# A change to a kernel

A Trainium2 kernel in raw Bass. Each change is traced through the code before it is run; then its result is given, and at the end why.

## The inputs

From the reference program:

~~~python
D_MODEL = 1024
BATCH = 1
SEQ = 256
DEPTH = 1
D_MIX = D_MODEL
D_CONV = D_MIX // 2
CONV_GROUPS = 8
CONV_GROUP_DIM = D_CONV // CONV_GROUPS
CONV_WIDTH = 3
GDN_HEADS = 4
GDN_HEAD_DIM = (D_MIX - D_CONV) // GDN_HEADS
GDN_WIDTH = GDN_HEADS * GDN_HEAD_DIM
GDN_CONV_WIDTH = 4
GDN_CHUNK = 64
D_FF = 2816
NORM_EPS = 1e-6
D_IN_PROJ = 3 * D_CONV + 4 * GDN_WIDTH + 2 * GDN_HEADS
CONV_DIM = 1024
CONV_KERNEL = 31
N_HEADS = 8
QK_NOPE_DIM = 128
QK_ROPE_DIM = 64
V_HEAD_DIM = 128
Q_LORA_RANK = 384
KV_LORA_RANK = 256
ROPE_THETA = 10000.0
Q_BLOCK = 128
D_FF_2 = 4 * D_MODEL
N_BRANCHES = 2
EPS = 1e-6
IN_WIDTHS = (2 * CONV_DIM, Q_LORA_RANK, KV_LORA_RANK, QK_ROPE_DIM, N_BRANCHES * D_MODEL)
IN_DIM = sum(IN_WIDTHS)
IN_SPLIT = tuple(int(v) for v in np.cumsum(IN_WIDTHS)[:-1])
_drawn_inputs = setup_inputs
def setup_inputs(seed=0):
    out = dict(first_inputs(seed))
    for name, value in second_inputs(seed + 1).items():
        if name != "x":
            out[name + "_2"] = value
    return out
def setup_inputs(seed=0):
    import zlib
    import numpy as np
    out = dict(_drawn_inputs(seed))
    spreads = {}
    factors = {'gdn_A_log': 3.783,
     'gdn_dt_bias': 8.0,
     'gdn_out_norm': 3.848,
     'ffn2_norm': 3.378,
     'b_ada_2': 3.886,
     'g_pre_mix_2': 7.503,
     'g_post_mix_2': 8.0,
     'g_pre_mlp_2': 8.0,
     'g_post_mlp_2': 8.0,
     'conv_b_2': 52.902,
     'conv_norm_g_2': 7.974,
     'conv_norm_b_2': 64.0,
     'q_norm_g_2': 8.0,
     'kv_norm_g_2': 8.0}
    for name, (base, spread) in spreads.items():
        noise = np.random.default_rng([zlib.crc32(name.encode()), seed]).standard_normal(out[name].shape)
        drawn = base * np.exp(spread * noise) if base else spread * noise
        out[name] = __import__('jax').numpy.asarray(drawn.astype(out[name].dtype))
    for name, factor in factors.items():
        out[name] = (out[name] * factor).astype(out[name].dtype)
    return out
~~~

## The kernel

This version passes the check below. Parts that the changes do not touch are left out, as marked.

~~~python
from contextlib import ExitStack
import numpy as np
import concourse.bass as bass
from concourse import mybir
F32 = mybir.dt.float32
F32R = mybir.dt.float32r
BF16 = mybir.dt.bfloat16
I32 = mybir.dt.int32
ACT = mybir.ActivationFunctionType
ALU = mybir.AluOpType
AX_X = mybir.AxisListType.X
P = 128
T = 256
D = 1024
KT = D // P
EPS = 1e-6
D_FF = 2816
FF_STEPS = D_FF // 256
D_CONV = 512
HEADS = 4
DH = 128
CH = 128
UNITS = HEADS * (T // CH)
LEVELS = 7
# ... lines 25 to 27 left out
NH = 8
NOPE = 128
ROPE = 64
Q_LAT = 384
KV_LAT = 256
D_MLP = 4096
# ... lines 34 to 54 stand in the diff
                      (0, "ffn2_norm", 8), (0, "final_norm", 8), (0, "conv_short_w", 12), (0, "gdn_conv_w", 48),
                      (1, "g_pre_mix_2", 8), (1, "g_post_mix_2", 8), (1, "g_pre_mlp_2", 8), (1, "g_post_mlp_2", 8),
                      (1, "conv_b_2", 8), (1, "conv_norm_g_2", 8), (1, "conv_norm_b_2", 8), (1, "q_norm_g_2", 3),
                      (1, "kv_norm_g_2", 2), (1, "c_2", 8), (1, "b_ada_2", 48)):
    VECS[_name] = (_g, _rows[_g])
    _rows[_g] += _n
_rows[2] = _rows[3] = 124
STAGE_ROWS = tuple(_rows)
def constants():
# ... lines 64 to 69 left out
    swap = np.zeros((P, P))
# ... lines 71 to 101 left out
    restart = np.ones((8, T))
# ... lines 103 to 114 left out
    def ffn(name):
        plan.extend([(name + "_gate", 0), (name + "_up", 0)])
        for k in range(1, FF_STEPS):
            plan.extend([(name + "_gate", k), (name + "_up", k), (name + "_down", k - 1)])
        plan.append((name + "_down", FF_STEPS - 1))
# ... lines 120 to 157 left out
PLAN = slab_plan()
# ... lines 159 to 165 left out
    phase, step = PLAN[s]
# ... lines 167 to 179 left out
        self.engine, self.semaphore, self.n = engine, semaphore, 0
# ... lines 181 to 183 left out
    def sync(self):
        self.engine.wait_ge(self.semaphore, self.n)
def slab_floats(s):
    phase, step = PLAN[s]
# ... lines 188 to 192 left out
def two_blocks(nc, a):
    with ExitStack() as ctx:
        def sem(name):
            return ctx.enter_context(nc.semaphore(name))
        def sb(name, shape, dt=F32, where=ctx):
            return where.enter_context(nc.sbuf_tensor(name, shape, dt))
        con = sb("con", [P, N_CONST])
        raw = sb("raw", [P, SLOTS, SLAB])
        wh = sb("wh", [P, SLOTS, SLAB], F32R)
        wl = sb("wl", [P, SLOTS, SLAB], F32R)
        resid = sb("resid", [P, KT, T])
# ... lines 204 to 210 stand in the diff
        rstd = sb("rstd", [P, T])
        std = sb("std", [P, T])
        zero = sb("zero", [1, 512], BF16)
        fh = sb("fh", [P, 2, T], F32R)
# ... lines 215 to 221 stand in the diff
        with ExitStack() as first:
            work1 = sb("work1", [P, 17600], where=first)
# ... lines 224 to 230 stand in the diff
            return con[0:rows, C[name]:C[name] + width]
        ident, ones = const("ident", P), const("ones", P)
        eps = const("eps", 1)
        def col(name, t, rows=P):
# ... lines 235 to 241 left out
        def spread(ap, n):
            return ap.unsqueeze(1).to_broadcast([ap.shape[0], n, ap.shape[1]])
# ... lines 244 to 250 left out
        def tiles(ap, n):
            return ap.rearrange("p (n t) -> p n t", n=n)
# ... lines 253 to 255 left out
        t_mat, tt_mat, x_mat = (w_qkvp[:, n * 1024:(n + 1) * 1024] for n in range(3))
# ... lines 257 to 285 left out
        qn = tiles(w_qn, KT)
# ... lines 287 to 293 left out
        kr_raw = w2(T)
        kr = w2(T)
        cosines = w2(T)
        sines = w2(T)
        stage = tiles(lt_mat[:, 0:512], 4)
# ... lines 299 to 308 left out
        def S(name):
            name = SHARED.get(name, (name, 0))[0]
            if name not in named:
                named[name] = sem("s_" + name)
            return named[name]
        def at(name, count):
            return S(name), count + SHARED.get(name, (name, 0))[1]
        slot_loaded = [sem(f"slot{i}_loaded") for i in range(SLOTS)]
# ... lines 317 to 323 left out
        rows = {n: w.rearrange("(k p) n -> p k n", p=P) for n, w in dram.items()}
# ... lines 325 to 329 left out
        def _(sp):
# ... lines 331 to 333 left out
            def free(s):
                if not isinstance(s, int) or s >= SLOTS:
                    sp.wait_ge(low_done, s - SLOTS + 1)
            def wide(s, slot_of, w, c0):
                free(s)
                sp.dma_start(slot(slot_of, KT), rows[w][:, :, bass.ds(c0, 256)]).then_inc(slot_loaded[slot_of % SLOTS], 16)
# ... lines 340 to 349 stand in the diff
                    wide(s + 1, s + 1, w_in, D_FF + 256 * k)
                    deep(s + 2, s + 2, w_out, k - 1)
                with sp.Fori(0, FF_STEPS - start) as i:
                    s = s0 + 3 * start - 1
# ... lines 354 to 359 stand in the diff
            ffn("ffn1", "ffn1_w_in", "ffn1_w_out", 2)
            for n, c0 in enumerate(MIX_COL):
                s = FIRST["mix"] + n
                if n == MIX_AB:
                    free(s)
                    dst = raw[:, s % SLOTS, 0:KT * P].rearrange("p (k m) -> p k m", k=KT)
                    for m, c in ((0, 3584), (32, 3588)):
                        sp.dma_start(dst[:, :, m:m + HEADS], rows["w_mix_in"][:, :, c:c + HEADS])\
# ... lines 368 to 380 stand in the diff
            free(s + 2)
            for m, c, n in ((0, gq + 512, 128), (128, gq + 640, ROPE), (192, gq + 640, ROPE)):
                sp.dma_start(slot(s + 2, KT)[:, :, m:m + n], rows["w_in_2"][:, :, c:c + n])\
                    .then_inc(slot_loaded[(s + 2) % SLOTS], 16)
            uq = rows["w_uq_2"].rearrange("p k (h c) -> p k h c", c=NOPE + ROPE)
            for n in range(3):
                s = FIRST["uq"] + n
                free(s)
                for k in range(3):
                    dst = slot(s, 3)[:, k, :]
                    if n < 2:
                        dst, src = dst.rearrange("p (h c) -> p h c", h=4), uq[:, k, 4 * n:4 * n + 4, 0:NOPE]
                    else:
                        dst, src = dst.rearrange("p (h c) -> p h c", h=NH), uq[:, k, :, NOPE:NOPE + ROPE]
                    sp.dma_start(dst, src).then_inc(slot_loaded[s % SLOTS], 16)
            ukv = rows["w_ukv_2"].rearrange("p k (h c) -> p k h c", c=2 * P)
            for n in range(2):
                s = FIRST["ukv"] + n
                free(s)
                for k in range(2):
                    dst = slot(s, 2)[:, k, :].rearrange("p (h c) -> p h c", h=NH)
                    sp.dma_start(dst, ukv[:, k, :, n * P:(n + 1) * P]).then_inc(slot_loaded[s % SLOTS], 16)
# ... lines 403 to 414 left out
            for tk in range(2):
                sp.wait_ge(*at("out_ready", 4 * (tk + 1)))
                sp.dma_start(out_rows[:, tk, :], upad_out[:, tk, :]).then_inc(S("stored"), 16)
            sp.wait_ge(*at("stored", 32))
        @block.gpsimd
        def _(pool):
            ps_ = Steps(pool, s_pstep)
# ... lines 422 to 439 stand in the diff
            pool.wait_ge(*at("glu", 4))
            for k in range(TAPS):
                for t in range(DVE_TILES, KT):
                    dst = conv[:, t, :] if k == 0 else tmp[:, t - DVE_TILES, :]
                    if k == 0:
                        ins = pool.tensor_scalar(dst, upad[:, t, k:k + T], tap(k, t), col("conv_b_2", t), ALU.mult, ALU.add)
                    else:
                        ins = pool.tensor_scalar(dst, upad[:, t, k:k + T], tap(k, t), 0.0, ALU.mult, ALU.add)
                ps_(ins)
                ps_.sync()
                if k:
                    ins = pool.tensor_tensor(conv[:, DVE_TILES:KT, :], conv[:, DVE_TILES:KT, :], tmp, ALU.add)
                    if k == TAPS - 1:
                        ins.then_inc(S("long_conv"), 1)
# ... lines 454 to 457 left out
        def _(act):
            st = Steps(act, s_astep)
            def cast(s):
                act.wait_ge(slot_loaded[s % SLOTS], landed(s))
                if s >= SLOTS:
                    act.wait_ge(taken, s - SLOTS + 1)
                n = slab_floats(s)
                act.activation(wh[:, s % SLOTS, 0:n], raw[:, s % SLOTS, 0:n], ACT.Copy).then_inc(high_done, 1)
            def cast_in_loop(s, i, per, count):
# ... lines 467 to 477 stand in the diff
                act.activation(dst, src, ACT.Sqrt, scale=1.0 / width, bias=eps[0:dst.shape[0], :]).then_inc(S(n + "_std"), 1)
            def ffn(name):
                s0 = FIRST[name + "_gate"]
                def silu(count):
                    act.wait_ge(*at(name + "_gate", count))
                    act.activation(hid[:, 1, :], hid[:, 0, :], ACT.Silu).then_inc(S(name + "_silu"), 1)
                def round_hidden(count):
                    act.wait_ge(*at(name + "_h", count))
# ... lines 486 to 491 stand in the diff
                    s = s0 + 2
                    cast_in_loop(s + 3, i, 3, 1)
                    silu(i + 2)
                    cast_in_loop(s + 4, i, 3, 1)
                    act.wait_ge(taken, i * 3 + (s + 3))
# ... lines 497 to 503 stand in the diff
                if name == "conv_short_w" or name == "gdn_conv_w":
                    src = src[0].rearrange("k (t p) -> (k t) p", p=P)
                elif name == "final_norm":
                    src = src.rearrange("(t p) -> t p", p=P)
                elif name == "gdn_out_norm":
# ... lines 509 to 533 stand in the diff
            for n in range(6):
                cast(s0 + n + 3)
                act.wait_ge(*at("conv4_done", 2 * (n + 1)))
                act.activation(qkv[:, 2 * n:2 * n + 2, :], qkv[:, 2 * n:2 * n + 2, :], ACT.Silu).then_inc(S("qkv_silu"), 1)
                if n < 4:
                    act.wait_ge(*at("qkv_silu", n + 1))
                    if n == 0:
# ... lines 541 to 547 stand in the diff
            act.wait_ge(*at("ab_one", 1))
            act.activation(small[0:4, 4, :], small[0:4, 3, :], ACT.Ln).then_inc(S("ab_ln"), 1)
            act.activation(beta_row[0:4, :], small[0:4, 5, :], ACT.Sigmoid).then_inc(S("beta"), 1)
            cast(s0 + 7 + 3)
# ... lines 552 to 567 left out
            act.activation(tiles(b_mat, 4)[:, :, 0:CH], g_row[:, :, CH:2 * CH], ACT.Exp).then_inc(S("g_exp"), 1)
# ... lines 569 to 596 left out
            for c in range(2):
                act.wait_ge(*at("o_mm", c + 1))
                act.activation(o_t[:, :, c * CH:(c + 1) * CH], tiles(ps[3 + 2 * c][:, :], 4), ACT.Copy).then_inc(S("o_t"), 1)
# ... lines 600 to 610 left out
            act.wait_ge(*at("ffn2_resid", 4))
            act.activation(kn[:, :, :], resid[:, :, :], ACT.Square).then_inc(S("f_sq"), 1)
            act.wait_ge(*at("x2_scaled", KT))
            act.activation(qn[:, :, :], resid[:, :, :], ACT.Square).then_inc(S("f_sq"), 1)
# ... lines 615 to 761 left out
        def _(dve):
# ... lines 763 to 772 left out
            def norm_in(n, gain):
                for t in range(KT):
                    dve.wait_ge(*at(n + "_xh", t + 1))
                    dve.scalar_tensor_tensor(xl[:, t, :], resid[:, t, :], col(gain, t), xh[:, t, :].bitcast(F32),
                                             ALU.mult, ALU.subtract).then_inc(S(n + "_xl"), 1)
            def inverse(n, dst, src):
                dve.wait_ge(*at(n + "_std", 1))
                dve.reciprocal(dst, src).then_inc(S(n + "_rstd"), 1)
# ... lines 781 to 783 left out
            def ffn(name, n):
                s0 = FIRST[name + "_gate"]
                def gate(s, count):
                    dve.wait_ge(taken, s + 1)
                    scaled(pair(hid[:, 0, :]), ps[4]).then_inc(S(name + "_gate"), 1)
                def up(s, count):
                    dve.wait_ge(taken, s + 1)
                    scaled(pair(hid[:, 2, :]), ps[5]).then_inc(S(name + "_up"), 1)
                def hidden(count):
                    dve.wait_ge(*at(name + "_silu", count))
                    dve.wait_ge(*at(name + "_up", count))
                    dve.tensor_tensor(hid[:, 3, :], hid[:, 1, :], hid[:, 2, :], ALU.mult).then_inc(S(name + "_h"), 1)
                def rest(count):
                    dve.wait_ge(*at(name + "_fh", count))
                    dve.tensor_tensor(fl[:, :, :], pair(hid[:, 3, :]), fh[:, :, :].bitcast(F32), ALU.subtract)\
                        .then_inc(S(name + "_fl"), 1)
                inverse(n, rstd[:, :], std[:, :])
                gate(s0, 1)
                sub(s0 + 3)
                up(s0 + 1, 1)
                sub(s0 + 4)
                hidden(1)
                rest(1)
                with dve.Fori(0, FF_STEPS - 1) as i:
                    s = s0 + 2
                    gate(i * 3 + s, i + 2)
                    sub_in_loop(s + 3, i, 3)
                    up(i * 3 + (s + 1), i + 2)
                    sub_in_loop(s + 4, i, 3)
                    hidden(i + 2)
                    rest(i + 2)
                    sub_in_loop(s + 5, i, 3)
                s = s0 + 3 * FF_STEPS - 1
                dve.wait_ge(taken, s + 1)
                for b in range(4):
                    dve.scalar_tensor_tensor(resid[:, 2 * b:2 * b + 2, :], pair(ps[b][:, :]), 0.5,
                                             resid[:, 2 * b:2 * b + 2, :], ALU.mult, ALU.add).then_inc(S(name + "_resid"), 1)
                sub(s + 3)
            dve.wait_ge(*at("x_turned", 4))
# ... lines 823 to 836 stand in the diff
            inverse("n2", rstd[:, :], std[:, :])
            s0 = FIRST["mix"]
            dve.wait_ge(*at("pads", 2))
            def evac(n, dst):
                dve.wait_ge(taken, s0 + n + 1)
                scaled(dst, ps[4 + n % 2]).then_inc(S("mix_evac"), 1)
                dve.wait_ge(*at("mix_evac", n + 1))
            for n in range(6):
                evac(n, qkvp[:, 2 * n:2 * n + 2, 3:3 + T])
                sub(s0 + n + 3)
                for k in range(4):
                    for t in (2 * n, 2 * n + 1):
                        if k == 0:
                            ins = dve.tensor_scalar(qkv[:, t, :], qkvp[:, t, 0:T], col("gdn_conv_w", t), None, ALU.mult)
                        else:
                            ins = dve.scalar_tensor_tensor(qkv[:, t, :], qkvp[:, t, k:k + T], col("gdn_conv_w", 12 * k + t),
                                                           qkv[:, t, :], ALU.mult, ALU.add)
                        if k == 3:
                            ins.then_inc(S("conv4_done"), 1)
                    if k < 3:
                        st(ins)
                        st.sync()
            dve.wait_ge(taken, s0 + MIX_AB + 1)
# ... lines 860 to 866 stand in the diff
            sub(s0 + MIX_AB + 3)
            dve.wait_ge(*at("ab_exp", 1))
            dve.tensor_scalar(small[0:4, 3, :], small[0:4, 2, :], 1.0, None, ALU.add).then_inc(S("ab_one"), 1)
# ... lines 870 to 888 left out
            dve.tensor_tensor_scan(g_cum[0:4, :], const("restart", T, 4), small[0:4, 4, :], 0.0, ALU.mult, ALU.add)\
# ... lines 890 to 896 left out
            dve.tensor_scalar(small[0:8, 7, :], small[0:8, 7, :], const("qk_scale", 1, 8), None, ALU.mult).then_inc(S("qk_row"), 1)
# ... lines 898 to 936 left out
            for b in range(2):
# ... lines 938 to 940 left out
                ins.then_inc(S("short_out"), 1)
# ... lines 942 to 952 left out
            st(dve.tensor_tensor(tiles(dt_mat, UNITS), tiles(dt_mat, UNITS), spread(const("upper", P), UNITS), ALU.mult))
            st.sync()
            for b in range(2):
                dve.wait_ge(*at("at_mm", b + 1))
                ins = dve.tensor_tensor(at_mat[:, b * 512:(b + 1) * 512], ps[b][:, :], dt_mat[:, b * 512:(b + 1) * 512], ALU.mult)
            ins.then_inc(S("at_done"), 1)
# ... lines 959 to 963 left out
            for b in range(2):
# ... lines 965 to 970 stand in the diff
                                  con[:, bass.ds(i * P + C["levels"], P)].unsqueeze(1).to_broadcast([P, UNITS, P]), ALU.mult)\
# ... lines 972 to 978 left out
                for b in range(2):
                    dve.wait_ge(*at("inv_y", i * 4 + (b + 3)))
                    dve.tensor_tensor(tt_mat[:, b * 512:(b + 1) * 512], tt_mat[:, b * 512:(b + 1) * 512], ps[4 + b][:, :],
                                      ALU.subtract).then_inc(S("inv_t"), 1)
                dve.wait_ge(*at("inv_t", i * 4 + 4))
            dve.wait_ge(*at("v_mm", 1))
# ... lines 985 to 1002 stand in the diff
                dve.wait_ge(*at("o_spread", b + 1))
# ... lines 1004 to 1012 left out
            for n in range(4):
                s = FIRST["mix_out"] + n
                dve.wait_ge(taken, s + 1)
                dve.tensor_tensor(resid[:, 2 * n:2 * n + 2, :], pair(ps[4 + n % 2][:, :]), resid[:, 2 * n:2 * n + 2, :],
                                  ALU.add).then_inc(S("mix_resid"), 1)
                sub(s + 3)
            dve.wait_ge(*at("mix_resid", 4))
            norm_in("n3", "ffn2_norm")
            ffn("ffn2", "n3")
            dve.wait_ge(*at("ffn2_resid", 4))
# ... lines 1023 to 1028 stand in the diff
            st.sync()
            dve.tensor_tensor(kr_raw, kr_raw, rstd[:, :], ALU.mult).then_inc(S("m2"), 1)
            dve.wait_ge(*at("x2_scaled", KT))
            st(dve.tensor_tensor(resid[:, :, :], resid[:, :, :], spread(rstd[:, :], KT), ALU.mult))
            st.sync()
            inverse("g", rstd[:, :], kr)
            for t in range(KT):
                st(dve.scalar_tensor_tensor(kn[:, t, :], resid[:, t, :], mods[:, 0, t:t + 1], rstd[:, :], ALU.mult, ALU.mult))
                st.sync()
                dve.tensor_scalar(kn[:, t, :], kn[:, t, :], ada[:, t:t + 1], None, ALU.add).then_inc(S("h_f"), 1)
# ... lines 1039 to 1041 left out
            for n in range(4):
                s = FIRST["glu"] + 2 * n
                sub(s + 3)
                dve.wait_ge(*at("glu_sig", n + 1))
                dve.tensor_tensor(upad[:, 2 * n:2 * n + 2, PAD:PAD + T], pair(ps[4][:, :]), pair(hid[:, 0, :]), ALU.mult)\
# ... lines 1047 to 1058 stand in the diff
            for dst, quarter, shift in ((sines, 0.0, 0.0), (cosines, 0.25, float(np.float32(np.pi / 2)))):
                st(dve.tensor_scalar(turns, ang, float(np.float32(1 / (2 * np.pi))), quarter, ALU.mult, ALU.add))
                st.sync()
                st(dve.tensor_scalar(turns, turns, magic, None, ALU.add))
# ... lines 1063 to 1065 left out
                src = ang
                for c in (c1, c2, c3):
                    st(dve.scalar_tensor_tensor(dst, turns, -c, src, ALU.mult, ALU.add))
                    st.sync()
                    src = dst
                st(dve.tensor_scalar(dst, dst, shift, lim, ALU.add, ALU.min))
                st.sync()
                ins = dve.tensor_scalar(dst, dst, -lim, None, ALU.max)
                if quarter:
                    ins.then_inc(S("angles"), 1)
# ... lines 1076 to 1099 left out
            dve.tensor_tensor(lat[:, 3:5, :], lat[:, 3:5, :], spread(hid[:, 1, T:2 * T], 2), ALU.mult).then_inc(S("lat_n"), 1)
# ... lines 1101 to 1112 left out
            dve.tensor_tensor(kr, kr, hid[:, 2, 0:T], ALU.add).then_inc(S("kr"), 1)
# ... lines 1114 to 1213 left out
            for t in range(KT):
                st(dve.scalar_tensor_tensor(qn[:, t, :], resid[:, t, :], mods[:, 2, t:t + 1], rstd[:, :], ALU.mult, ALU.mult))
                st.sync()
                dve.tensor_scalar(qn[:, t, :], qn[:, t, :], ada[:, 24 + t:25 + t], None, ALU.add).then_inc(S("h2_f"), 1)
                dve.wait_ge(*at("h2_xh", t + 1))
                dve.tensor_tensor(xl[:, t, :], qn[:, t, :], xh[:, t, :].bitcast(F32), ALU.subtract).then_inc(S("h2_xl"), 1)
# ... lines 1220 to 1251 left out
        def _(pe):
# ... lines 1253 to 1279 left out
            def column_sums(n, src, k_tiles, out, ready, signal=True):
                pe.wait_ge(*at(*ready))
                for k in range(k_tiles):
                    mm = pe.matmul(out, ones, src(k), start=(k == 0), stop=(k == k_tiles - 1), skip_group_check=True)
                if signal:
# ... lines 1285 to 1290 stand in the diff
                column_sums(n, lambda k: sq[:, k, :], KT, ps[6][:, 0:T], (n + "_sq", 1))
# ... lines 1292 to 1297 stand in the diff
                    pe.wait_ge(*at(name + "_gate", i + 1))
                    wide(i * 3 + s, ps[4], xh, xl, slab=s)
                    pe.wait_ge(*at(name + "_up", i + 1))
# ... lines 1301 to 1315 stand in the diff
                for t in (2 * b, 2 * b + 1):
                    for tk in range(2):
# ... lines 1318 to 1325 stand in the diff
                if n >= 2:
                    pe.wait_ge(*at("mix_evac", n - 1))
                wide(s0 + n, ps[4 + n % 2], xh, xl, m_tiles=1 if n == MIX_AB else 2, **kw)
            mix(0, tile_ready="n2_xl", tile_base=one)
            column_sums("n2", lambda k: sq[:, k, :], KT, ps[6][:, 0:T], ("n2_sq", 1))
            for n in range(1, 9):
                mix(n)
            def row_sums(n, name, count, ready):
                pe.wait_ge(*at(*ready))
                sel = const(name, 8 * count).rearrange("p (t r) -> p t r", r=8)
                for t in range(count):
                    mm = pe.matmul(ps[0][0:8, 0:T], sel[:, t, :], sq[:, t, :], start=(t == 0), stop=(t == count - 1),
                                   skip_group_check=True)
                mm.then_inc(S(n + "_stat"), 1)
            def spread_rows(n, name, src, count, k_rows, banks=0):
                sel = const(name, P * count, k_rows).rearrange("p (t m) -> p t m", m=P)
                for t in range(count):
                    mm = pe.matmul(ps[banks + t // 2][:, (t % 2) * T:(t % 2 + 1) * T], sel[:, t, :], src,
                                   start=(t % 2 == 0), stop=True, skip_group_check=True)
                    if t % 2:
                        mm.then_inc(S(n), 1)
            pe.wait_ge(*at("ffn1_resid", 4))
            row_sums("qk", "row_of", 8, ("qk_sq", 4))
            mix(9)
            pe.wait_ge(*at("qk_row", 1))
            spread_rows("qk_spread", "row_sel", small[0:8, 7, :], 8, 8)
            mix(10)
# ... lines 1353 to 1391 left out
            for u in range(UNITS):
# ... lines 1393 to 1408 stand in the diff
            pe.wait_ge(*at("inv_start", 2))
# ... lines 1410 to 1423 stand in the diff
            mm.then_inc(S("v_mm"), 1)
            for h in range(HEADS):
                mm = pe.matmul(unit(ps[1], h), unit(k_be, h), unit(tt_mat, HEADS + h), start=(h == 0), stop=True,
                               skip_group_check=True)
# ... lines 1428 to 1443 left out
            for h in range(HEADS):
                pe.matmul(unit(ps[5], h), unit(state, h), q_n[:, h, CH:2 * CH], start=(h == 0), stop=False, skip_group_check=True)
                mm = pe.matmul(unit(ps[5], h), unit(v_new, HEADS + h), unit(at_mat, HEADS + h), start=False, stop=True,
                               skip_group_check=True)
# ... lines 1448 to 1455 left out
                wide(FIRST["mix_out"] + n, ps[4 + n % 2], xh, xl, "mo_xl" if n == 0 else None, lambda k: k // 2 + 1)
            pe.wait_ge(*at("mix_resid", 3))
            ffn("ffn2", "n3", ("mix_resid", 4))
            column_sums("f", lambda k: kn[:, k, :], KT, ps[6][:, 0:T], ("f_sq", 1))
            column_sums("f", lambda k: qn[:, k, :], KT, ps[7][:, 0:T], ("f_sq", 2))
            for n in range(4):
                s = FIRST["glu"] + 2 * n
                if n:
                    pe.wait_ge(*at("glu", n))
# ... lines 1465 to 1481 left out
            pe.matmul(ps[7][:, 0:T], swap, kr_raw, start=True, stop=True).then_inc(S("kr_swap"), 1)
# ... lines 1483 to 1509 left out
            for b in range(2):
                pe.matmul(pair(ps[6 + b][:, :]), swap, qr_raw[:, 2 * b:2 * b + 2, :], start=True, stop=True).then_inc(S("q_swap"), 1)
# ... lines 1512 to 1616 left out
~~~

## The check

Each version is built for the chip and then run in the instruction-level simulator with its race detector on. The run must end, and the outputs must be finite and agree with the reference within bounds. A version can fail by a data race, a semaphore race, a deadlock, NaN or inf, wrong values, a read of memory that it has not written, or a refusal by the build. The simulator fills memory that was never written with NaN and refuses most reads of bytes that still belong to an earlier tile.

## Change 1, to the kernel above

~~~diff
--- before.py
+++ after.py
@@ -34,21 +34,23 @@
 MLP_STEPS = D_MLP // 256
 POOL_TILES = 3
 DVE_TILES = KT - POOL_TILES
+N_VEC_0 = 8
 N_VEC = 21
 ATT_SCALE = float((NOPE + ROPE) ** -0.5)
 SLOTS = 3
 SLAB = 2048
-ADA_SLAB = 1024
 ADA_TILES = 6 * KT
+ADA_STEPS = ADA_TILES // 2
+ADA_MIX = 4
 _at = 0
 C = {}
-for _name, _width in (("ident", P), ("ones", P), ("swap", P), ("upper", P), ("levels", LEVELS * P),
+for _name, _width in (("ident", P), ("ones", P), ("eps", 1), ("inv_freq", 1), ("qk_scale", 1), ("half_pi", 1), ("swap", P), ("upper", P), ("levels", LEVELS * P),
                       ("causal", 3 * P), ("row_of", 64), ("grp_row_of", 32), ("row_sel", 8 * P),
-                      ("grp_sel", 4 * P), ("restart", T), ("inv_freq", 1), ("eps", 1), ("qk_scale", 1),
-                      ("half_pi", 1)):
+                      ("grp_sel", 4 * P), ("restart", T)):
     C[_name] = _at
     _at += _width
 N_CONST = _at
+N_CONST_FIRST = C["swap"]
 VECS = {}
 _rows = [0, 0, 0, 0]
 for _g, _name, _n in ((0, "ffn1_norm", 8), (0, "mix_norm", 8), (0, "conv_out_norm", 4), (0, "gdn_out_norm", 1),
@@ -204,7 +206,8 @@
         xh = sb("xh", [P, KT, T], F32R)
         xl = sb("xl", [P, KT, T], F32R)
         vec = sb("vec", [P, 4, P])
-        ada_raw = sb("ada_raw", [P, 2, ADA_SLAB])
+        ada_raw = sb("ada_raw", [P, KT, 256])
+        ada_sum = sb("ada_sum", [P, 256])
         ada = sb("ada", [P, ADA_TILES])
         mods = sb("mods", [P, 4, KT])
         c_act = sb("c_act", [P, KT])
@@ -215,7 +218,6 @@
         fl = sb("fl", [P, 2, T], F32R)
         hid = sb("hid", [P, 4, 2 * T])
         a_log = sb("a_log", [4, 2])
-        ipos = sb("ipos", [P, T], I32)
         g_cum = sb("g_cum", [4, T])
         beta_row = sb("beta_row", [4, T])
         att_col = sb("att_col", [P, 16])
@@ -224,7 +226,7 @@
         yh = sb("yh", [P, KT, T], F32R)
         yl = sb("yl", [P, KT, T], F32R)
         work2 = sb("work2", [P, 13560])
-        pt_mem = ada_raw[:, :, :].rearrange("p a b -> p (a b)")
+        pt_mem = ada_raw[:, :, :].rearrange("p k m -> p (k m)")
         pool_mem = pt_mem[:, 6 * P:6 * P + POOL_TILES * T]
         ps = [ctx.enter_context(nc.psum_tensor(f"ps{i}", [P, 512], F32)) for i in range(8)]
         def const(name, width, rows=P):
@@ -340,10 +342,15 @@
             def deep(s, slot_of, w, step):
                 free(s)
                 sp.dma_start(slot(slot_of, 2), rows[w][:, bass.ds(step * 2, 2), :]).then_inc(slot_loaded[slot_of % SLOTS], 16)
+            def modulation(step):
+                if not isinstance(step, int) or step:
+                    sp.wait_ge(*at("ada_free", step))
+                sp.dma_start(ada_raw[:, :, :], rows["w_ada_2"][:, :, bass.ds(step * 256, 256)]).then_inc(S("ada_loaded"), 16)
             def ffn(name, w_in, w_out, start):
                 s0 = FIRST[name + "_gate"]
                 wide(s0, s0, w_in, 0)
                 wide(s0 + 1, s0 + 1, w_in, D_FF)
+                modulation(0 if name == "ffn1" else FF_STEPS - 1 + ADA_MIX)
                 for k in range(1, start):
                     s = s0 + 3 * k - 1
                     wide(s, s, w_in, 256 * k)
@@ -354,6 +361,7 @@
                     wide(s + i * 3, s, w_in, i * 256 + 256 * start)
                     wide(s + 1 + i * 3, s + 1, w_in, i * 256 + (D_FF + 256 * start))
                     deep(s + 2 + i * 3, s + 2, w_out, i + (start - 1))
+                    modulation(i + (1 if name == "ffn1" else FF_STEPS + ADA_MIX))
                 s = s0 + 3 * FF_STEPS - 1
                 deep(s, s, w_out, FF_STEPS - 1)
             sp.dma_start(sq.rearrange("p (a b) t -> p a (b t)", a=2), x_rows).then_inc(S("x_loaded"), 16)
@@ -368,13 +376,18 @@
                             .then_inc(slot_loaded[s % SLOTS], 16)
                 else:
                     wide(s, s, "w_mix_in", c0)
+                if n % 4 == 3:
+                    modulation(FF_STEPS - 1 + n // 4)
+            modulation(FF_STEPS - 1 + 3)
             for n in range(4):
                 wide(FIRST["mix_out"] + n, FIRST["mix_out"] + n, "w_mix_out", 256 * n)
-            ffn("ffn2", "ffn2_w_in", "ffn2_w_out", 1)
+            ffn("ffn2", "ffn2_w_in", "ffn2_w_out", 2)
             for n in range(4):
                 s = FIRST["glu"] + 2 * n
                 wide(s, s, "w_in_2", 256 * n)
                 wide(s + 1, s + 1, "w_in_2", 1024 + 256 * n)
+            sp.wait_ge(*at("ffn2_resid", 4))
+            sp.dma_start(cosines.bitcast(I32), a["positions_2"].to_broadcast([P, T])).then_inc(S("pos_loaded"), 16)
             s = FIRST["lat"]
             wide(s, s, "w_in_2", gq)
             wide(s + 1, s + 1, "w_in_2", gq + 256)
@@ -422,18 +435,25 @@
             pool.memset(zero[:, :], 0.0).then_inc(S("zero"), 1)
             pool.memset(qkvp[:, :, 0:3], 0.0).then_inc(S("pads"), 1)
             pool.memset(mpad[:, :, 0:2], 0.0).then_inc(S("pads"), 1)
-            for n in range(2):
-                pool.dma_start(ada_raw[:, n, :].rearrange("p (k m) -> p k m", k=KT),
-                               rows["w_ada_2"][:, :, n * P:(n + 1) * P]).then_inc(S(f"ada{n}_loaded"), 16)
-            pool.wait_ge(*at("conv4_done", 12))
-            for m in (t_mat, tt_mat):
-                pool.tensor_copy(tiles(m, UNITS), spread(ident, UNITS)).then_inc(S("inv_start"), 1)
-            with pool.Fori(0, ADA_TILES // 2 - 1) as i:
-                for n in range(2):
-                    pool.wait_ge(*at("ada_taken", i * 2 + (n + 1)))
-                    pool.dma_start(ada_raw[:, n, :].rearrange("p (k m) -> p k m", k=KT),
-                                   rows["w_ada_2"][:, :, bass.ds(i * 256 + (2 + n) * P, P)])\
-                        .then_inc(S(f"ada{n}_loaded"), 16)
+            pool.wait_ge(*at("x_in", 4))
+            pool.dma_start(con[:, N_CONST_FIRST:], a["table"][:, N_CONST_FIRST:]).then_inc(S("con_rest"), 16)
+            pool.wait_ge(*at("c_act", 1))
+            def modulation(step):
+                flat = ada_raw[:, :, :].rearrange("p k m -> p (k m)")
+                pool.wait_ge(*at("ada_loaded", step * 16 + 16))
+                pool.tensor_tensor(ada_raw[:, :, :], ada_raw[:, :, :], c_act[:, :].unsqueeze(2).to_broadcast([P, KT, 256]),
+                                   ALU.mult).then_inc(S("ada_part"), 1)
+                pool.wait_ge(*at("ada_part", step * 3 + 1))
+                pool.tensor_tensor(flat[:, 0:1024], flat[:, 0:1024], flat[:, 1024:2048], ALU.add).then_inc(S("ada_part"), 1)
+                pool.wait_ge(*at("ada_part", step * 3 + 2))
+                pool.tensor_tensor(flat[:, 0:512], flat[:, 0:512], flat[:, 512:1024], ALU.add).then_inc(S("ada_part"), 1)
+                pool.wait_ge(*at("ada_part", step * 3 + 3))
+                if not isinstance(step, int) or step:
+                    pool.wait_ge(*at("ada_taken", step))
+                pool.tensor_tensor(ada_sum[:, :], flat[:, 0:256], flat[:, 256:512], ALU.add).then_inc(S("ada_free"), 1)
+            modulation(0)
+            with pool.Fori(0, ADA_STEPS - 1) as i:
+                modulation(i + 1)
             pool.wait_ge(*at("ffn2_resid", 4))
             pool.memset(upad[:, :, 0:PAD], 0.0).then_inc(S("upads"), 1)
             tmp = tiles(work_pool[:, :], POOL_TILES)
@@ -467,11 +487,13 @@
                 act.wait_ge(slot_loaded[s % SLOTS], i * (16 * count) + landed(s))
                 act.wait_ge(taken, i * per + (s - SLOTS + 1))
                 act.activation(wh[:, s % SLOTS, :], raw[:, s % SLOTS, :], ACT.Copy).then_inc(high_done, 1)
-            def norm_in(n, ready, gain):
+            def norm_in(n, ready, gain, before_squares=None):
                 for t in range(KT):
                     if t % 2 == 0:
                         act.wait_ge(*at(ready, t // 2 + 1))
                     act.activation(xh[:, t, :], resid[:, t, :], ACT.Copy, scale=col(gain, t)).then_inc(S(n + "_xh"), 1)
+                if before_squares:
+                    before_squares()
                 act.activation(sq[:, :, :], resid[:, :, :], ACT.Square).then_inc(S(n + "_sq"), 1)
             def root(n, src, dst, width):
                 act.wait_ge(*at(n + "_stat", 1))
@@ -486,6 +508,10 @@
                     act.activation(fh[:, :, :], pair(hid[:, 3, :]), ACT.Copy).then_inc(S(name + "_fh"), 1)
                 cast(s0 + 3)
                 silu(1)
+                if name == "ffn1":
+                    g, r = VECS["c_2"]
+                    act.wait_ge(*at("vec", 2))
+                    act.activation(c_act[:, :], vec[:, g, r:r + KT], ACT.Silu).then_inc(S("c_act"), 1)
                 cast(s0 + 4)
                 round_hidden(1)
                 with act.Fori(0, FF_STEPS - 1) as i:
@@ -497,7 +523,7 @@
                     round_hidden(i + 2)
                     cast_in_loop(s + 5, i, 3, 1)
                 cast(s0 + 3 * FF_STEPS + 2)
-            act.dma_start(con[:, :], a["table"]).then_inc(S("con"), 16)
+            act.dma_start(con[:, 0:N_CONST_FIRST], a["table"][:, 0:N_CONST_FIRST]).then_inc(S("con"), 16)
             n_vec = 0
             for name, (g, r) in VECS.items():
                 src = a[name]
@@ -509,25 +535,20 @@
                     src = src
                 else:
                     src = src.rearrange("a (t p) -> (a t) p", p=P)
-                act.dma_start(stage[r:r + src.shape[0], g, :], src).then_inc(S("vec_loaded"), 16)
+                act.dma_start(stage[r:r + src.shape[0], g, :], src).then_inc(S(f"vec{g}_loaded"), 16)
                 n_vec += 1
             taps = a["conv_w_2"][0].rearrange("k (t p) -> (k t) p", p=P)
             for g in range(2):
-                act.dma_start(stage[0:124, 2 + g, :], taps[g * 124:(g + 1) * 124, :]).then_inc(S("vec_loaded"), 16)
+                act.dma_start(stage[0:124, 2 + g, :], taps[g * 124:(g + 1) * 124, :]).then_inc(S("vec1_loaded"), 16)
                 n_vec += 1
             assert n_vec == N_VEC
             act.dma_start(a_log[:, 0:1], a["gdn_A_log"].rearrange("a h -> h a")).then_inc(S("small_loaded"), 16)
             act.dma_start(a_log[:, 1:2], a["gdn_dt_bias"].rearrange("a h -> h a")).then_inc(S("small_loaded"), 16)
-            act.dma_start(ipos[:, :], a["positions_2"].to_broadcast([P, T])).then_inc(S("small_loaded"), 16)
-            for s in range(SLOTS):
-                cast(s)
-            act.wait_ge(*at("con", 16))
             act.wait_ge(*at("vec", 1))
-            norm_in("n1", "x_in", "ffn1_norm")
+            norm_in("n1", "x_in", "ffn1_norm", lambda: (cast(0), cast(1)))
+            cast(2)
             root("n1", ps[6][:, 0:T], std[:, :], D)
             ffn("ffn1")
-            g, r = VECS["c_2"]
-            act.activation(c_act[:, :], vec[:, g, r:r + KT], ACT.Silu).then_inc(S("c_act"), 1)
             norm_in("n2", "ffn1_resid", "mix_norm")
             root("n2", ps[6][:, 0:T], std[:, :], D)
             s0 = FIRST["mix"]
@@ -541,7 +562,7 @@
                         act.wait_ge(*at("n2_stat", 1))
                     act.activation(sq[:, 2 * n:2 * n + 2, :], qkv[:, 2 * n:2 * n + 2, :], ACT.Square).then_inc(S("qk_sq"), 1)
             cast(s0 + 6 + 3)
-            act.wait_ge(*at("small_loaded", 48))
+            act.wait_ge(*at("small_loaded", 32))
             act.wait_ge(*at("ab_abs", 1))
             st(act.activation(a_log[:, 0:1], a_log[:, 0:1], ACT.Exp))
             act.activation(small[0:4, 2, :], small[0:4, 1, :], ACT.Exp).then_inc(S("ab_exp"), 1)
@@ -823,14 +844,16 @@
             for b in range(4):
                 dve.tensor_copy(resid[:, 2 * b:2 * b + 2, :], pair(ps[4 + b][:, :])).then_inc(S("x_in"), 1)
             dve.wait_ge(*at("vec_turned", 1))
-            for g in range(4):
-                ins = dve.tensor_copy(vec[:, g, 0:STAGE_ROWS[g]], ps[0][:, g * P:g * P + STAGE_ROWS[g]])
-            ins.then_inc(S("vec"), 1)
+            dve.tensor_copy(vec[:, 0, 0:STAGE_ROWS[0]], ps[0][:, 0:STAGE_ROWS[0]]).then_inc(S("vec"), 1)
             dve.wait_ge(*at("vec", 1))
+            dve.wait_ge(*at("x_in", 4))
+            norm_in("n1", "ffn1_norm")
             for s in range(SLOTS):
                 sub(s)
-            dve.wait_ge(*at("x_in", 4))
-            norm_in("n1", "ffn1_norm")
+            dve.wait_ge(*at("vec_turned", 2))
+            for g in range(1, 4):
+                ins = dve.tensor_copy(vec[:, g, 0:STAGE_ROWS[g]], ps[1][:, g * P:g * P + STAGE_ROWS[g]])
+            ins.then_inc(S("vec"), 1)
             ffn("ffn1", "n1")
             dve.wait_ge(*at("ffn1_resid", 4))
             norm_in("n2", "mix_norm")
@@ -860,7 +883,7 @@
             dve.tensor_tensor(small[0:4, 5, :], ps[4][0:4, 0:T], rstd[0:4, :], ALU.mult)
             st(dve.tensor_tensor(small[0:4, 0, :], ps[4][32:36, 0:T], rstd[32:36, :], ALU.mult))
             st.sync()
-            dve.wait_ge(*at("small_loaded", 48))
+            dve.wait_ge(*at("small_loaded", 32))
             dve.tensor_scalar(small[0:4, 0, :], small[0:4, 0, :], a_log[:, 1:2], None, ALU.add).then_inc(S("mix_evac"), 1)
             dve.wait_ge(*at("mix_evac", MIX_AB + 1))
             dve.scalar_tensor_tensor(small[0:4, 1, :], small[0:4, 0, :], -1.0, small[0:4, 0, :], ALU.mult, ALU.min).then_inc(S("ab_abs"), 1)
@@ -965,6 +988,8 @@
                 dve.wait_ge(*at("mo_xh", b + 1))
                 dve.tensor_tensor(xl[:, 2 * b:2 * b + 2, :], cb[:, 2 * b:2 * b + 2, :], xh[:, 2 * b:2 * b + 2, :].bitcast(F32),
                                   ALU.subtract).then_inc(S("mo_xl"), 1)
+            for m in (t_mat, tt_mat):
+                dve.tensor_copy(tiles(m, UNITS), spread(ident, UNITS)).then_inc(S("inv_start"), 1)
             dve.wait_ge(*at("inv_start", 2))
             with dve.Fori(0, LEVELS) as i:
                 dve.tensor_tensor(tiles(b_mat, UNITS), tiles(lt_mat, UNITS),
@@ -985,18 +1010,6 @@
             dve.tensor_copy(v_new[:, 0:512], ps[0][:, :]).then_inc(S("v_new"), 1)
             dve.wait_ge(*at("v_mm", 2))
             dve.tensor_copy(v_new[:, 512:1024], ps[4][:, :]).then_inc(S("v_new"), 1)
-            dve.wait_ge(*at("ada_taken", ADA_TILES))
-            g, r = VECS["b_ada_2"]
-            st(dve.tensor_tensor(ada[:, :], ps[7][:, 0:ADA_TILES], vec[:, g, r:r + ADA_TILES], ALU.add))
-            st.sync()
-            def vecs(name):
-                g, r = VECS[name]
-                return vec[:, g, r:r + KT]
-            dve.scalar_tensor_tensor(mods[:, 0, :], ada[:, 8:16], 1.0, vecs("g_pre_mix_2"), ALU.add, ALU.mult)
-            dve.tensor_tensor(mods[:, 1, :], ada[:, 16:24], vecs("g_post_mix_2"), ALU.mult)
-            dve.scalar_tensor_tensor(mods[:, 2, :], ada[:, 32:40], 1.0, vecs("g_pre_mlp_2"), ALU.add, ALU.mult)
-            st(dve.tensor_tensor(mods[:, 3, :], ada[:, 40:48], vecs("g_post_mlp_2"), ALU.mult))
-            st.sync()
             inverse("o", small[0:8, 7, :], small[0:8, 6, :])
             dve.wait_ge(*at("gz_silu", 2))
             for b in range(2):
@@ -1023,6 +1036,18 @@
             dve.wait_ge(*at("f_sq", 1))
             for t in range(KT):
                 dve.tensor_scalar(resid[:, t, :], resid[:, t, :], col("final_norm", t), None, ALU.mult).then_inc(S("x2_scaled"), 1)
+            dve.wait_ge(*at("ada_taken", ADA_STEPS))
+            g, r = VECS["b_ada_2"]
+            st(dve.tensor_tensor(ada[:, :], ps[7][:, 0:ADA_TILES], vec[:, g, r:r + ADA_TILES], ALU.add))
+            st.sync()
+            def vecs(name):
+                g, r = VECS[name]
+                return vec[:, g, r:r + KT]
+            dve.scalar_tensor_tensor(mods[:, 0, :], ada[:, 8:16], 1.0, vecs("g_pre_mix_2"), ALU.add, ALU.mult)
+            dve.tensor_tensor(mods[:, 1, :], ada[:, 16:24], vecs("g_post_mix_2"), ALU.mult)
+            dve.scalar_tensor_tensor(mods[:, 2, :], ada[:, 32:40], 1.0, vecs("g_pre_mlp_2"), ALU.add, ALU.mult)
+            st(dve.tensor_tensor(mods[:, 3, :], ada[:, 40:48], vecs("g_post_mlp_2"), ALU.mult))
+            st.sync()
             inverse("f", rstd[:, :], std[:, :])
             dve.wait_ge(*at("f_stat", 2))
             st(dve.tensor_tensor(kr_raw, ps[7][:, 0:T], rstd[:, :], ALU.mult))
@@ -1047,12 +1072,12 @@
                     .then_inc(S("glu"), 1)
                 sub(s + 4)
             dve.wait_ge(*at("glu", 4))
-            dve.wait_ge(*at("small_loaded", 48))
+            dve.wait_ge(*at("pos_loaded", 16))
             c1, c2, c3 = two_pi()
             magic = 12582912.0
             lim = 3.1415925
             ang, turns = hid[:, 1, 0:T], hid[:, 1, T:2 * T]
-            st(dve.tensor_copy(ang, ipos[:, :]))
+            st(dve.tensor_copy(ang, cosines.bitcast(I32)))
             st.sync()
             st(dve.tensor_scalar(ang, ang, const("inv_freq", 1), None, ALU.mult))
             st.sync()
@@ -1285,6 +1310,12 @@
                     mm.then_inc(S(n + "_stat"), 1)
             def one(k):
                 return k + 1
+            def modulate(step):
+                pe.wait_ge(*at("ada_free", step + 1))
+                for m in range(2):
+                    mm = pe.matmul(ps[7][:, bass.ds(step * 2 + m, 1)], ada_sum[:, m * P:(m + 1) * P], ones[:, 0:1], start=True,
+                                   stop=True, skip_group_check=True)
+                mm.then_inc(S("ada_taken"), 1)
             def ffn(name, n, prev_free):
                 s0 = FIRST[name + "_gate"]
                 wide(s0, ps[4], xh, xl, n + "_xl", one)
@@ -1292,6 +1323,8 @@
                 if prev_free:
                     pe.wait_ge(*at(*prev_free))
                 wide(s0 + 1, ps[5], xh, xl)
+                if name == "ffn1":
+                    pe.wait_ge(*at("vec", 2))
                 clear_sums()
                 with pe.Fori(0, FF_STEPS - 1) as i:
                     s = s0 + 2
@@ -1301,15 +1334,11 @@
                     wide(i * 3 + (s + 1), ps[5], xh, xl, slab=s + 1)
                     pe.wait_ge(*at(name + "_fl", i + 1))
                     deep(i * 3 + (s + 2), slab=s + 2)
+                    modulate(i + (0 if name == "ffn1" else FF_STEPS - 1 + ADA_MIX))
                 pe.wait_ge(*at(name + "_fl", FF_STEPS))
                 deep(s0 + 3 * FF_STEPS - 1)
             pe.wait_ge(*at("con", 16))
             pe.wait_ge(*at("zero", 1))
-            pe.wait_ge(*at("vec_loaded", 16 * N_VEC))
-            for g in range(4):
-                n = STAGE_ROWS[g]
-                mm = pe.transpose(ps[0][:, g * P:g * P + n], stage[0:n, g, :], ident[0:n, 0:n])
-            mm.then_inc(S("vec_turned"), 1)
             pe.wait_ge(*at("x_loaded", 16))
             xin = sq.rearrange("p (a b) t -> p a (b t)", a=2)
             for b in range(4):
@@ -1318,8 +1347,15 @@
                         mm = pe.transpose(ps[4 + b][:, (t % 2) * T + tk * P:(t % 2) * T + (tk + 1) * P],
                                           xin[:, tk, t * P:(t + 1) * P], ident)
                 mm.then_inc(S("x_turned"), 1)
+            pe.wait_ge(*at("vec0_loaded", 16 * N_VEC_0))
+            n = STAGE_ROWS[0]
+            pe.transpose(ps[0][:, 0:n], stage[0:n, 0, :], ident[0:n, 0:n]).then_inc(S("vec_turned"), 1)
+            pe.wait_ge(*at("vec1_loaded", 16 * (N_VEC - N_VEC_0)))
+            for g in range(1, 4):
+                n = STAGE_ROWS[g]
+                mm = pe.transpose(ps[1][:, g * P:g * P + n], stage[0:n, g, :], ident[0:n, 0:n])
+            mm.then_inc(S("vec_turned"), 1)
             pe.wait_ge(*at("x_in", 4))
-            pe.wait_ge(*at("vec", 1))
             ffn("ffn1", "n1", None)
             s0 = FIRST["mix"]
             def mix(n, **kw):
@@ -1393,16 +1429,8 @@
                 mm = pe.transpose(unit(ps[4 + u // 4], u % 4), chan(k_n, u), ident)
                 if u % 4 == 3:
                     mm.then_inc(S("k_turned"), 1)
-            def modulate(tile, n):
-                pe.wait_ge(*at(f"ada{n}_loaded", 8 * (tile - n) + 16))
-                w = ada_raw[:, n, :].rearrange("p (k m) -> p k m", k=KT)
-                for k in range(KT):
-                    mm = pe.matmul(ps[7][:, bass.ds(tile, 1)], w[:, k, :], c_act[:, k:k + 1], start=(k == 0),
-                                   stop=(k == KT - 1), skip_group_check=True)
-                mm.then_inc(S("ada_taken"), 1)
-            pe.wait_ge(*at("c_act", 1))
-            for t in range(6):
-                modulate(t, t % 2)
+            for n in range(ADA_MIX):
+                modulate(FF_STEPS - 1 + n)
             pe.wait_ge(*at("at_done", 1))
             pe.wait_ge(*at("k_nat", 8))
             pe.wait_ge(*at("v_nat", 8))
@@ -1410,14 +1438,10 @@
             with pe.Fori(0, LEVELS) as i:
                 pe.wait_ge(*at("inv_b", i + 1))
                 per_unit(0, "inv_x", lambda u: unit(b_mat, u), lambda u: unit(t_mat, u))
-                for n in range(3):
-                    modulate(i * 6 + (6 + n), n % 2)
                 pe.wait_ge(*at("inv_xv", i + 1))
                 pe.wait_ge(*at("inv_xa", i + 1))
                 per_unit(2, "inv_y", lambda u: unit(tt_mat, u), lambda u: unit(x_mat, u))
                 per_unit(4, "inv_y", lambda u: unit(x_mat, u), lambda u: unit(tt_mat, u))
-                for n in range(3, 6):
-                    modulate(i * 6 + (6 + n), n % 2)
             pe.wait_ge(*at("inv_t", 4 * LEVELS))
             for h in range(HEADS):
                 mm = pe.matmul(unit(ps[0], h), unit(tt_mat, h), unit(v_beta, h), start=(h == 0), stop=True, skip_group_check=True)
~~~

### Trace

1. The hunks, in the diff's order.
- Constants: `N_VEC_0`, `ADA_STEPS` = 48/2 = 24, `ADA_MIX` = 4. `eps`, `inv_freq`, `qk_scale`, `half_pi` move ahead of `swap`, and `N_CONST_FIRST = C["swap"]` = 260.
- SBUF: `ada_raw` reshaped to [P,8,256], `ada_sum` [P,256] added, `ipos` removed, `pt_mem` re-expressed.
- SP: `modulation(step)` loads on `ada_loaded` and waits `ada_free`; ffn2 starts at 2; positions go to `cosines` on `pos_loaded`.
- Pool: the tail of `con` is loaded on `con_rest`. Products and folds use `ada_part`, `ada_free` and `ada_taken`. The `t_mat`/`tt_mat` copies leave.
- ACT: `norm_in` hook, earlier `c_act`, short `con` load, `vec{g}_loaded`, `small_loaded` 32.
- DVE: `vec` in two parts from ps[0] and ps[1]; `inv_start` copies arrive; the `ada`/`mods` block moves after `x2_scaled`; positions read from `cosines`.
- PE: new `modulate` into ps[7], calls inside both ffn loops and 4 in the mix, transposes reordered, `vec` 2 waited before `clear_sums`.

2. Space. `ada_raw` stays 2048 floats per partition. `ada_sum` adds 256 floats and `ipos` frees 256 words. There is no net growth.

3. Do step numbers match on all three engines? FF_STEPS = 11. PE takes 0..9 in ffn1, `FF_STEPS - 1 + n` = 10..13, then `i + 14` = 14..23, which makes 24. Pool takes 0, then `i + 1` for i = 0..22, also 24. SP in ffn1 takes 0, then a loop of 11-2 = 9 trips giving 1..9. In the mix, n = 3, 7, 11 give 10, 11, 12 if there are 15 slabs (3592 columns: 14 of 256 plus the AB slab). Then comes 13. ffn2 takes 10+4 = 14, then `i + 15` for nine trips, 15..23. The counts agree.

4. Can the chain deadlock? Pool step 0 needs `ada_loaded` 16 and `c_act` 1. ACT makes `c_act` after `silu(1)` and `vec` 2. DVE gives `vec` 2 before its ffn, from transposes that PE does before its ffn. SP trip 0 waits `ada_free` 1, which needs no PE modulation. Pool step 1 waits `ada_taken` 1, given at the end of PE trip 0, which uses slabs 2, 3 and 4, issued by SP before its loop. PE trip 1 waits `ada_free` 2, fed by the step 1 load at the end of SP trip 0. Last trip: PE i = 9 needs step 9, issued at SP i = 8. No cycle shows.

5. Pool folds. Step 5 waits `ada_loaded` 96, then `ada_part` 16, 17, 18, then `ada_taken` 5. The increments are three per step, so 15 + 1, 2, 3 match. The last add reads `flat[:, 0:512]` and signals `ada_free` 6; SP's refill for step 6 waits `ada_free` 6. Only one load is in flight per count. Operands are all SBUF, which suits GpSimd. `ada_sum` is rewritten only after `ada_taken` for the previous step. This closes.

6. `modulate` in PSUM: each column is one matmul with `start=True` at width 1. Clearing has_written bits leaves data in other columns, and nothing accumulates across columns, so columns 0..47 survive each other. The banks `x_turned` used were emptied before PE's `x_in` 4 wait.

7. Vectors. Group 0 lands under `vec0_loaded`, 8 loads: ffn1_norm, mix_norm, conv_out_norm, gdn_out_norm, ffn2_norm, final_norm, conv_short_w, gdn_conv_w. That is 8. Group 1 has 11 names plus 2 tap loads, 13 = 21-8. Groups 1..3 read ps[1] and `vec` 2 precedes `clear_sums`. Good.

8. Removed waits for the first constants: ACT no longer waits `con` before `eps`, but `root` waits `n1_stat`, from a PE that waited `con` 16. DVE and Pool work follows `x_in`, behind the same PE wait. That part closes.

9. Who waits for the rest of the table? `pool.dma_start(con[:, N_CONST_FIRST:], ...).then_inc(S("con_rest"), 16)` covers `swap`, `upper`, `levels`, `causal`, `row_of`, `row_sel`, `restart` and more. Readers include PE `row_sums("qk", "row_of", ...)`, PE `spread_rows` on `row_sel`, DVE `const("restart", T, 4)`, DVE `C["levels"]` and PE `swap`. No added line waits on `con_rest`. The name is new to the diff, so an unchanged left-out line cannot be its wait: with nothing incrementing it, the earlier version would have hung.

10. Could another wait order the DMA indirectly? Pool's next line waits `c_act` and goes on; its later increments show only that the DMA was issued. The Trainium skill's DMA page says only the full completion count of 16 shows that the data landed, and that neither queue nor engine order replaces it. So the write of `con[:, 260:]` and the PE read of `row_of` have no ordering. In time the data probably lands long before, but a race detector needs an order. This is a data race.

11. The moved `ada` block, with ps[7]. DVE order is now: `x2_scaled` 1..8, wait `ada_taken` 24, then `tensor_tensor(ada[:, :], ps[7][:, 0:ADA_TILES], ...)`. ACT waits `x2_scaled` 8, squares into `qn`, gives `f_sq` 2. PE then runs `column_sums("f", qn, ..., ps[7][:, 0:T], ("f_sq", 2))`, waiting only on `f_sq` 2. `x2_scaled` 8 fires before DVE's ps[7] read, so nothing orders that read before the PE's overwrite of columns 0..255. Previously the read sat back in the mix. This is a second race on one bank, though DVE's read probably starts first, as the ACT square and first sum take longer.

12. Other places. `inv_start` copies run on DVE with `dve.wait_ge(*at("inv_start", 2))` before the loop; PE also waits 2. The position load waits `ffn2_resid` 4 and DVE waits `pos_loaded` 16; other uses of the `cosines` bytes are in lines left out.

13. Weighing: no earlier build fault or deadlock shows. The unwaited `con_rest` load comes first and holds on every schedule; the ps[7] overwrite is a second unordered pair. Values may well come out right, but the forecast is a reported data race.

Verdict before the run: it fails with a data race (chance of passing: 4 in 100).

### Result

The version failed with a data race.

~~~text
RaceCondition: Single-core race (core 0)
READ(con) without proper synchronization with prior op WRITE(con) that updates s_con_rest to 16, but this READ only waited on s_con_rest >= 0. The prior op is SDMA packets on SWDGE queue 0 (qPoolDynamic) engines 0,1,2,3,4,5,6,7,8,9,10,11,12,13,14,15 (#0 on engine 0).
Prior Instruction I-386 :  PL DMACopy wait:S[s_resid_ready]>=4 out=[dt.float32@con_set+260:[[3684, 128], [1, 3424]]] in=[dt.float32@in_table_set+260:[[3684, 128], [1, 3424]]] queue=qPoolDynamic mode=Copy oob_is_err=True cce_op=AluOpType.bypass single_packet=False ant_dge_precooked=False  update:S[s_con_rest]+=16
Current Instruction I-3535 :  PE Matmult wait:S[s_qk_sq]>=4 out=[dt.float32@ps0_set:[[512, 8], [1, 256]]] in=[dt.float32@work1_set+6180:[[17600, 128], [1, 256]], dt.float32@con_set+1796:[[3684, 128], [1, 8]]] start_tensor_calc=True stop_tensor_calc=False tile_size=(128, 32) tile_position=(0, 0) 
~~~

## Trying a fix

Steps 9 and 10 found it: I-386 writes `con` from column 260 and adds 16 to `s_con_rest`; I-3535, PE's `row_of` read at 1796, waited only for 0. PE, DVE and ACT each need that wait before the mix. Step 11's ps[7] read also moves ahead of `x2_scaled`.

~~~diff
--- before.py
+++ after.py
@@ -550,4 +550,5 @@
             root("n1", ps[6][:, 0:T], std[:, :], D)
             ffn("ffn1")
+            act.wait_ge(*at("con_rest", 16))
             norm_in("n2", "ffn1_resid", "mix_norm")
             root("n2", ps[6][:, 0:T], std[:, :], D)
@@ -857,4 +858,5 @@
             ffn("ffn1", "n1")
             dve.wait_ge(*at("ffn1_resid", 4))
+            dve.wait_ge(*at("con_rest", 16))
             norm_in("n2", "mix_norm")
             inverse("n2", rstd[:, :], std[:, :])
@@ -1035,10 +1037,10 @@
             dve.wait_ge(*at("ffn2_resid", 4))
             dve.wait_ge(*at("f_sq", 1))
-            for t in range(KT):
-                dve.tensor_scalar(resid[:, t, :], resid[:, t, :], col("final_norm", t), None, ALU.mult).then_inc(S("x2_scaled"), 1)
             dve.wait_ge(*at("ada_taken", ADA_STEPS))
             g, r = VECS["b_ada_2"]
             st(dve.tensor_tensor(ada[:, :], ps[7][:, 0:ADA_TILES], vec[:, g, r:r + ADA_TILES], ALU.add))
             st.sync()
+            for t in range(KT):
+                dve.tensor_scalar(resid[:, t, :], resid[:, t, :], col("final_norm", t), None, ALU.mult).then_inc(S("x2_scaled"), 1)
             def vecs(name):
                 g, r = VECS[name]
@@ -1358,4 +1360,5 @@
             pe.wait_ge(*at("x_in", 4))
             ffn("ffn1", "n1", None)
+            pe.wait_ge(*at("con_rest", 16))
             s0 = FIRST["mix"]
             def mix(n, **kw):
~~~

The full 16 orders the table before every later reader, and the load depends only on `x_in`, so no wait cycle forms. The `ada` read completes before `x2_scaled` 8, then `f_sq` 2, then PE's overwrite of ps[7]; step 23 is taken inside ffn2. The remaining risk lies in left-out lines: another use of ps[7] in the mix, where modulation columns now live longer, or of the `cosines` bytes. A pass is somewhat likelier than not. Chance of passing: 66 in 100.

The patched version deadlocked.

~~~text
DeadlockException: Deadlock detected!
simulate(): machine quiescent with 15 timeline(s) still parked — deadlock:
  Core 0: PL waits for PE, PE waits for DVE, DVE waits for ACT, ACT waits for SP, SP waits for PL.
  The program has branches, so an instruction said to be still to come may never run.
  Core 0: PL is stuck at I-423 (TensorTensor, kernel.py:453): s_ada_taken (Sem121) is 10 and must be >= 11. 
~~~

### A second try, on top of the first

The races named first no longer stop the run; a deadlock they hid now shows, which step 4 missed by following only the ffn trips. Pool, in step 11, needs `ada_taken` 11 and has the 10 that ffn1's loop gives. The eleventh comes from `modulate(10)`, which PE reaches only after the `k_turned` transposes. SP, at n = 11, calls `modulation(12)`, which waits `ada_free` 12, the end of Pool's step 11. So the remaining mix slabs are never loaded; the ring through ACT and DVE to PE likely runs over them. A repair can take step 10 before slab 12 is needed, and step 11 before SP's load 13, which precedes the `mix_out` slabs. Moving SP's loads only to the end of the mix slabs would leave ACT's prefetching casts at risk. So PE takes step 10 after `mix(8)` and step 11 after `mix(10)`; the last two stay.

~~~diff
--- before.py
+++ after.py
@@ -1370,4 +1370,5 @@
             for n in range(1, 9):
                 mix(n)
+            modulate(FF_STEPS - 1)
             def row_sums(n, name, count, ready):
                 pe.wait_ge(*at(*ready))
@@ -1390,4 +1391,5 @@
             spread_rows("qk_spread", "row_sel", small[0:8, 7, :], 8, 8)
             mix(10)
+            modulate(FF_STEPS)
             mix(11)
             pe.wait_ge(*at("g_cum", 1))
@@ -1433,5 +1435,5 @@
                 if u % 4 == 3:
                     mm.then_inc(S("k_turned"), 1)
-            for n in range(ADA_MIX):
+            for n in range(2, ADA_MIX):
                 modulate(FF_STEPS - 1 + n)
             pe.wait_ge(*at("at_done", 1))
~~~

Loads 10 and 11 follow slabs 3 and 7 and need only counts from ffn1 and step 9 or 10, so PE's two earlier calls can finish. They give `ada_taken` 12, Pool reaches `ada_free` 13, and SP passes loads 12 and 13 without waiting for the transposes. The total stays 24. Left-out lines may still reuse ps[7] or the `cosines` bytes, where a race or wrong values could hide. A pass is moderately likely. Chance of passing: 66 in 100.

The patched version passed the check.

The pass shows that the `con_rest` waits together remove the reported race, and that the two earlier `modulate` calls break the cycle; the patched version was not run on a chip. It keeps the split load and all 24 steps, and `x2_scaled` now waits for `ada_taken` 24. "PE, DVE and ACT each need that wait" claims too much. No printed ACT line reads the tail. DVE's printed reads of it come after `inverse("n2", ...)`, which waits for `n2_std`; ACT gives that only after PE's `n2_stat`, and PE gives that after its own `con_rest` wait. So by the printed lines PE's wait is enough; whether a left-out line needs the other two is not shown. "The races named first no longer stop the run": only the `con` race had. The ps[7] hunk was not tested alone.

## Why change 1 failed

The deciding rule is that, with no explicit drain of Pool and no later load on its queue in between, as here, a reader has to be ordered after a wait for the completion count of the load that brings its bytes, either its own wait or one that its other waits place before it. The Trainium skill's DMA page agrees that only the full count shows that the data has landed. Before the change, one load filled the whole table, and the wait for `con` 16 covered `row_of` too.

The second fault turns on another rule: an in-order queue may not wait for work that needs its own later loads. Before the change the modulation loads stood in Pool's queue, so SP's own queue held no modulation wait ahead of its slab loads.

On a chip nothing orders the pair on `con` either. The whole first feed-forward lies between them, so the data has likely landed in time, but no run shows it.

The trace in hindsight. The forecast was right, and steps 9 and 10 decided it by the pair that the message names. Step 4's "No cycle shows" did not follow SP through the mix, and the first try's run deadlocked there, so step 13's "Values may well come out right" does not hold either; the first try's forecast, "no wait cycle forms", was true only of the `con_rest` waits. Step 11's pair on ps[7] was reported by no run, because the first version stopped at the `con` race and the first try had already moved the `ada` read; by the printed waits of the first version nothing ordered it. The patched version puts the `ada` read before `x2_scaled`, which orders it. Step 3 assumed 15 slabs, and 3592 columns fit that.

To carry over. When one load is split in two, list every reader of the second part and find the wait on the new semaphore that comes before it, on its own engine or on one that its other waits order it behind. When loads are slotted into an in-order queue, check that the wait before each does not need work fed by later loads of that queue.
